# A change to a kernel

A Trainium2 kernel in raw Bass. Each change is traced through the code before it is run; then its result is given, and at the end why.

## The inputs

From the reference program:

~~~python
D_MODEL = 1024
BATCH = 1
SEQ = 512
DEPTH = 1
N_META = 16
BLOCK = 128
PAD = BLOCK - N_META
CHUNK = 64
HG_HEADS = D_MODEL // 128
HG_DK = 128
HG_DV = 128
HG_KDIM = HG_HEADS * HG_DK
HG_WIDTH = HG_HEADS * HG_DV
DA_HEADS = D_MODEL // 128
DA_D = 64
DA_WIDTH = DA_HEADS * 2 * DA_D
ROPE_DIM = DA_D // 4
ROPE_THETA = 500000.0
EPS = 1e-6
PROJ_SIZES = (HG_KDIM, HG_KDIM, HG_WIDTH, HG_WIDTH,
              DA_WIDTH, DA_WIDTH, DA_WIDTH, DA_WIDTH, D_MODEL, D_MODEL)
PROJ_WIDTH = sum(PROJ_SIZES)
kernel_name = "hgrn2_diffattn_gated_hybrid"
_drawn_inputs = setup_inputs
def setup_inputs(seed: int = 0) -> dict:
    key = jax.random.key(seed)
    ks = jax.random.split(key, 14)
    f32 = jnp.float32
    nrm = lambda k, shape, s: jax.random.normal(k, shape, f32) * s
    return {
        "x": nrm(ks[0], (BATCH, SEQ, D_MODEL), 1.0),
        "meta_tokens": nrm(ks[1], (N_META, D_MODEL), 1.0),
        "norm_g": 1.0 + nrm(ks[2], (DEPTH, D_MODEL), 0.02),
        "w_in": nrm(ks[3], (DEPTH, D_MODEL, PROJ_WIDTH), D_MODEL ** -0.5),
        "hg_lb_logits": nrm(ks[4], (DEPTH + 1, HG_KDIM), 0.5),
        "hg_norm_g": 1.0 + nrm(ks[5], (DEPTH, HG_DV), 0.02),
        "da_lambda": nrm(ks[6], (DEPTH, 4, DA_D), 0.1),
        "da_norm_g": 1.0 + nrm(ks[7], (DEPTH, 2 * DA_D), 0.02),
        "w_branch_a": nrm(ks[8], (DEPTH, HG_WIDTH, D_MODEL), HG_WIDTH ** -0.5),
        "w_branch_b": nrm(ks[9], (DEPTH, DA_WIDTH, D_MODEL), DA_WIDTH ** -0.5),
        "w_out": nrm(ks[10], (DEPTH, D_MODEL, D_MODEL), D_MODEL ** -0.5),
        "final_g": 1.0 + nrm(ks[11], (D_MODEL,), 0.02),
    }
def setup_inputs(seed=0):
    import zlib
    import numpy as np
    out = dict(_drawn_inputs(seed))
    spreads = {}
    factors = {'norm_g': 3.44, 'hg_norm_g': 8.0, 'da_norm_g': 8.0, 'final_g': 2.827}
    for name, (base, spread) in spreads.items():
        noise = np.random.default_rng([zlib.crc32(name.encode()), seed]).standard_normal(out[name].shape)
        drawn = base * np.exp(spread * noise) if base else spread * noise
        out[name] = __import__('jax').numpy.asarray(drawn.astype(out[name].dtype))
    for name, factor in factors.items():
        out[name] = (out[name] * factor).astype(out[name].dtype)
    return out
~~~

## The kernel

This version passes the check below. Parts that the changes do not touch are left out, as marked.

~~~python
from dataclasses import dataclass
import numpy as np
import concourse.bass as bass
from concourse import mybir
F32 = mybir.dt.float32
F32R = mybir.dt.float32r
BF16 = mybir.dt.bfloat16
U8 = mybir.dt.uint8
ALU = mybir.AluOpType
ACT = mybir.ActivationFunctionType
AX = mybir.AxisListType
P = 128
D = 1024
SEQ = 512
META = 16
TOK = META + SEQ
KT = D // P
HEADS = D // P
CH = SEQ // P
NT = CH + 1
# ... lines 21 to 27 left out
HUGE = 3e38
LEVELS = [1 << i for i in range(7)]
# ... lines 30 to 32 left out
UNIT = 1024
BLK = 512
SLOTS = 7
UNIT_SLOTS = 4
SLOT_OF = (0, 2, 3, 1)
SETS = 2
UNITS = 4
PARTS = 7
# ... lines 41 to 53 stand in the diff
HEAD_PAIRS = PAIRS_A_HEAD * HEADS - 2
ALL_PAIRS = HEAD_PAIRS + GATES
B0 = UNITS_END + PARTS * ALL_PAIRS + PART_ORDER.index(4) + 1
# ... lines 57 to 61 left out
Y_BANKS = ((1, 0, 2, 3), (4, 5, 6, 7))
OUT_BANKS = ((1, 4, 0, 5), (2, 6, 3, 7))
SLOTS_FIRST = 8 * UNITS + 4 * PARTS - 2
SLOTS_A_HEAD = 2 * PARTS * PAIRS_A_HEAD
HG_STEPS = ["l1", "l2", "l4", "l8", "l16", "l32", "l64", "keys", "values", "sums", "out", "turn"]
AT_STEPS = ["s0", "s1", "values", "t0", "s2", "a0", "t1", "a1", "t2", "s3", "a2", "t3", "a3", "turn"]
# ... lines 68 to 93 stand in the diff
    bias = np.zeros((P, SEQ), np.float32)
    bias[:, SEQ - P:] = np.where(k <= q, np.float32(0), np.float32(NEG))
    masks = np.zeros((P, len(LEVELS), 2, 2, P // 2), np.uint8)
# ... lines 97 to 112 left out
def build(nc, x, meta_tokens, norm_g, w_in, lb_logits, hg_norm_g, da_lambda, da_norm_g,
# ... lines 114 to 118 left out
        return nc.alloc_sbuf_tensor_at(name, shape, dt, offset=offset), offset + (size + 31) // 32 * 32
# ... lines 120 to 126 left out
    w_sum, o = at("w_sum", [P, SETS, BLK], F32, o)
    w_hi, o = at("w_hi", [P, UNIT_SLOTS, UNIT], F32R, o)
    w_lo, o = at("w_lo", [P, UNIT_SLOTS, UNIT], F32R, o)
# ... lines 130 to 145 left out
    kT, o = at("kT", [P, TOK], F32, o)
# ... lines 147 to 159 left out
    on = st
# ... lines 161 to 192 left out
    taken = [0]
# ... lines 194 to 199 left out
    ss, ms, rstd, half_neg, ss2 = (cols(NT) for _ in range(5))
    nb, l_1, l_2, e_l = (cols(CH) for _ in range(4))
    nb_meta, r_2, c_2 = cols(2), cols(1), cols(1)
    ps = nc.alloc_psum_tensor("ps", [P, 8, 512], F32)
    def bank(i):
        return ps[:, i, :]
    B_CHAIN, B_OUT, B_S, B_T, B_A = (1, 3), 3, 4, 6, 7
    PAIR = ps[:, 0:2, 0:TOK // 2]
    def level_bank(e):
        return B_T if e % 2 else B_A
    sem = nc.alloc_semaphore
    ident_in, norm_in, meta_in, rows_ready, tables_in = (sem(n) for n in (
        "ident_in", "norm_in", "meta_in", "rows_ready", "tables_in"))
    x_loaded = [sem(f"x_loaded{i}") for i in range(CH)]
    xres_loaded = sem("xres_loaded")
    left_stored, right_stored = sem("left_stored"), sem("right_stored")
# ... lines 216 to 230 stand in the diff
    t1_sum, t3_sum, t_hi_ready, t_ready = sem("t1_sum"), sem("t3_sum"), sem("t_hi_ready"), sem("t_ready")
    t2_sum, t4_sum = sem("t2_sum"), sem("t4_sum")
    oahi_ready, oalo_ready = sem("oahi_ready"), sem("oalo_ready")
    v_pre, a_pre, g_pre, pe_pre = sem("v_pre"), sem("a_pre"), sem("g_pre"), sem("pe_pre")
    x_half = sem("x_half")
    u_ready_hi, u_ready_lo = sem("u_ready_hi"), sem("u_ready_lo")
# ... lines 237 to 240 left out
    k_ready, lvl_ready, lvl_taken = sem("k_ready"), sem("lvl_ready"), sem("lvl_taken")
    hg_done, at_done = sem("hg_done"), sem("at_done")
    ktok_ready, va_ready, st_ready = sem("ktok_ready"), sem("va_ready"), sem("st_ready")
    vb_ready = sem("vb_ready")
    rotated, rothi_ready = sem("rotated"), sem("rothi_ready")
    o_squared, ms_ready, rstd_ready, on_ready, og_ready = (sem(n) for n in (
        "o_squared", "ms_ready", "rstd_ready", "on_ready", "og_ready"))
    rope_ready, gate_ready, th_ready = sem("rope_ready"), sem("gate_ready"), sem("th_ready")
    meta_scored, scores_seen = sem("meta_scored"), sem("scores_seen")
    nb_ready, exp_done, p_ready, pT_ready = sem("nb_ready"), sem("exp_done"), sem("p_ready"), sem("pT_ready")
# ... lines 251 to 260 stand in the diff
        return blk(a, PART_ORDER.index(j))
    def raw_at(r):
        return w_raw[:, r, :]
    def part_src(pr, j):
        a_1, a_2 = raw_at(2 * pr.set), raw_at(2 * pr.set + 1)
        return (a_1[:, 0:BLK], w_sum[:, pr.set, :], a_2[:, 0:BLK], a_1[:, BLK:], a_2[:, BLK:], a_1[:, 0:BLK],
                a_1[:, BLK:])[j]
    def sets_done(pr):
        return 16 * (pr.loads - 2)
# ... lines 270 to 278 stand in the diff
            act.wait_ge(w_used, free)
        act.activation(w_hi[:, slot, :], raw_at(r), ACT.Copy).then_inc(hi_ready, 1)
        if negate:
            act.activation(w_lo[:, slot, :], raw_at(r), ACT.Copy, scale=-1.0).then_inc(unit_neg, 1)
# ... lines 283 to 294 stand in the diff
                act.wait_ge(s3_added[pr.set], sets_done(pr))
            elif j == 4:
                act.wait_ge(late_loaded[pr.set], sets_done(pr))
# ... lines 298 to 322 stand in the diff
    def backwards(a, k):
        return walk(a[:, k, :], META + HALF + P - 1, (P, CH // 2), (-1, P))
# ... lines 325 to 328 left out
    def hg(h, step):
        return HG * (h + 1) + HG_STEPS.index(step) + 1
    def atn(h, step):
        return AT * (h + 1) + AT_STEPS.index(step) + 1
# ... lines 333 to 343 left out
    with block:
        @block.sync
        def _(sp):
            def load(r, src):
                sp.dma_start(raw_at(r), src.rearrange("u p n -> p (u n)")).then_inc(w_loaded[r], 16)
# ... lines 349 to 361 stand in the diff
                half_columns(h, cols[1], 2 * pr.set + 1, 1).then_inc(late_loaded[pr.set], 16)
            def load_set(pr, h, cols):
                base_21(pr, h, cols)
                columns(h, cols[0], 2 * pr.set)
                half_columns(h, cols[1], 2 * pr.set + 1, 0).then_inc(w_loaded[2 * pr.set + 1], 16)
                half_columns(h, cols[1], 2 * pr.set + 1, 1).then_inc(late_loaded[pr.set], 16)
# ... lines 368 to 374 left out
            def loads_of_head(h, last):
                for p in range(PAIRS_A_HEAD):
                    before = pair_of(h, p - 2) if p >= 2 else pair_of(h - 1, p + 2)
# ... lines 378 to 419 left out
            for n in range(GATES):
                before = gate_pair(n - 2) if n >= 2 else pair_of(HEADS - 1, n + 2)
                load_pair(gate_pair(n), before, n + 2, (GA, GB))
            sp.dma_start(g_fin[:, :], final_g.rearrange("(a n) -> a n", a=1).to_broadcast([P, D])) \
                .then_inc(xres_loaded, 16)
# ... lines 425 to 432 stand in the diff
                load(u % 4, (w_branch_a, w_branch_b)[j][d:d + 1, :, :])
            for half in range(2):
                for c in range(4):
                    u = BRANCH_UNITS + 4 * half + c
                    sp.wait_ge(lo_ready, LOWS_OPENED + u - 3)
# ... lines 438 to 447 left out
        def _(pool):
# ... lines 449 to 461 left out
            def add_s3(pr):
                r = 2 * pr.set
                pool.wait_ge(w_loaded[r], 16 * pr.loads)
                pool.wait_ge(w_loaded[r + 1], 16 * pr.loads)
                pool.sem_inc(adds_begun, 1)
                pool.dma_start(raw_at(r + 1)[:, 0:BLK], raw_at(r)[:, 0:BLK], accum_op=ALU.add) \
                    .then_inc(s3_added[pr.set], 16)
            def add_s1(pr):
                pool.wait_ge(base_loaded[pr.set], sets_done(pr))
                pool.wait_ge(late_loaded[pr.set], sets_done(pr))
                pool.sem_inc(adds_begun, 1)
# ... lines 473 to 518 stand in the diff
            pool.drain()
            for t in range(CH):
                pool.wait_ge(o_ms, t + 1)
                pool.tensor_tensor(rstd[:, t:t + 1], ms[:, t:t + 1], half_neg[:, 0:1], ALU.pow).then_inc(o_rstd, 1)
        @block.tensor
        def _(pe):
# ... lines 525 to 558 left out
            def section(s, slot, ks):
                for k in ks:
                    w = tuple(a[:, slot, k * P:(k + 1) * P] for a in (w_hi, w_lo))
                    if s in (0, 1, 4):
                        for b in range(2):
                            last = three(recurrent_out(s, b), w, recurrent_in(s, b, k), k == 0 and (s, b) != (1, 1),
# ... lines 565 to 588 left out
            def part(pr, j, half, meta):
# ... lines 590 to 604 left out
                for k in (2 * half, 2 * half + 1):
# ... lines 606 to 615 left out
                    last = three(dst, w, rhs, j in (0, 1) and k == 0, k == KT // 2 - 1)
# ... lines 617 to 633 left out
            def half_section(s, half):
                pe.wait_ge(lo_ready, s + 1)
                pe.wait_ge(u_ready_lo, (3, NT)[half])
                for k in range(KT):
                    last = three(recurrent_out(s, half), tuple(a[:, s + 3 & 3, k * P:(k + 1) * P] for a in (w_hi, w_lo)),
# ... lines 639 to 657 left out
                section(s, s + 3 & 3, range(KT))
            def level(h, e):
# ... lines 660 to 665 stand in the diff
                    mm.then_inc(hg_done, 1)
                    return
                pe.wait_ge(lvl_ready, 7 * h + e - 1)
                if e > 3:
                    pe.wait_ge(lvl_taken, 7 * h + e - 2)
# ... lines 671 to 704 left out
            def outputs(h):
# ... lines 706 to 708 left out
                for c in range(CH):
                    dst = bank(B_OUT)[:, c * P:(c + 1) * P]
                    pe.matmul(dst, aa[:, c, :], v_a[:, c, :], start=c == 0, stop=False, skip_group_check=True)
                    mm = pe.matmul(dst, qq[:, c * P:(c + 1) * P], st[:, c, :], start=False, stop=True, skip_group_check=True)
                mm.then_inc(hg_done, 1)
            def turn(h, branch, b, done):
                pe.wait_ge(on_ready, 2 * h + 1 + branch)
                for c in range(CH):
                    dst = bank(b)[:, c * P:(c + 1) * P]
                    mm = pe.transpose(dst[:, ::-1] if branch == 0 and c >= CH // 2 else dst, on[:, c, :], ident[:, :])
                mm.then_inc(done, 1)
            def scores(h, b):
                if b == 0:
                    pe.wait_ge(rope_ready, h + 1)
                    pe.wait_ge(lvl_taken, 7 * h + 1)
# ... lines 724 to 813 left out
            def head(h, last):
                for t in range(SLOTS_A_HEAD):
                    p, step = t // (2 * PARTS), t % (2 * PARTS)
                    j = PART_ORDER[step // 2]
                    if j != 4:
                        pr = pair_of(h, p)
                    else:
                        pr = pair_of(h, p - 1) if p > 0 else pair_of(h - 1, PAIRS_A_HEAD - 1)
                    part(pr, j, step % 2, not last or p < 2)
                    mixers(h, t, HG_AT, AT_AT)
# ... lines 824 to 884 left out
        def _(act):
# ... lines 886 to 969 left out
            def save_p1(pr):
                act.wait_ge(w_used, used(pr, 1))
                act.wait_ge(c22_out, pr.q)
                act.activation(p_1[:, :], bank(2)[:, 0:HALF], ACT.Copy).then_inc(p1_saved, 1)
            def save_p50(pr):
                act.wait_ge(w_used, used(pr, 5))
                act.wait_ge(c12_out, pr.q)
                act.activation(p_50[:, :], chain_of(pr), ACT.Copy).then_inc(p50_saved, 1)
            def seed(pr, normed=None):
                act.wait_ge(w_used, used(pr, 0))
                if normed is not None:
                    act.wait_ge(on_ready, normed)
                if not (isinstance(pr.q, int) and pr.q < 2):
                    act.wait_ge(c21_taken, pr.q - 1)
                act.activation(chain_of(pr), bank(0)[:, META:META + HALF], ACT.Copy, scale=-1.0) \
                    .then_inc(seeded, 1)
# ... lines 986 to 999 left out
            def f_of(h):
                hcol = bass.ds(h, 1)
                act.activation(f[:, :], kk[:, :], ACT.Identity, scale=f_mul[:, hcol], bias=f_add[:, hcol])
                act.activation(kk[:, :], kk[:, :], ACT.Identity, scale=f_neg[:, hcol], bias=f_mul[:, hcol]) \
                    .then_inc(f_ready, 1)
            def square(h, branch, b, done, step):
# ... lines 1006 to 1011 stand in the diff
                for comp in range(2):
                    e, at_nb = (e1, e2)[comp][:, b % 2, 0:n], 2 * (b % 2) + comp
                    act.activation(e, e, ACT.Exp, bias=nb[:, at_nb:at_nb + 1], scale=-1.0,
                                   accum_out=(l_1, l_2)[comp][:, b:b + 1]).then_inc(exp_done, 1)
            def probs_out(h, b):
                act.wait_ge(at_done, atn(h, f"t{b}"))
                if b == 0:
                    act.activation(v_b[0:META, CH, :], bank(B_T)[0:META, 256:256 + P], ACT.Copy)
                act.activation(pT[:, 0:b + 1, :].rearrange("p j q -> p (j q)"), bank(B_T)[:, 0:(b + 1) * P], ACT.Copy)
                act.activation(pT[0:META, CH, :], bank(B_T if b < CH - 1 else B_A)[0:META, 3 * P:], ACT.Copy) \
                    .then_inc(pT_ready, 1)
# ... lines 1023 to 1050 left out
            def c_21(h, p, last):
# ... lines 1052 to 1064 left out
            def tanh_z(h, branch):
                q = pair_of(h, branch).q
                act.wait_ge(c21_taken, q + 1)
                act.wait_ge(c22_out, q + 1)
                act.wait_ge(gate_ready, 2 * h + 2 + branch)
                act.activation(th_z[:, :], (gate_a, gate_b)[branch][:, :], ACT.Tanh, scale=0.5).then_inc(th_ready, 1)
# ... lines 1071 to 1082 left out
            def first_head():
                p_2, p_3, p_4 = pair_of(0, 2), pair_of(0, 3), pair_of(1, 0)
# ... lines 1085 to 1092 left out
                t_high(2, t3_sum, 3)
                exps(0, 0)
# ... lines 1095 to 1101 stand in the diff
                take_first(7)
                probs_out(0, 0)
# ... lines 1104 to 1112 left out
                part_hi(act, p_3, 5)
                probs_out(0, 1)
# ... lines 1115 to 1120 stand in the diff
                part_hi(act, p_3, 6)
                part_hi(act, p_4, 0)
# ... lines 1123 to 1128 left out
                probs_out(0, 3)
                part_hi(act, p_4, 5)
# ... lines 1131 to 1208 stand in the diff
            head(HEADS - 1, True)
            def branch_hi(u):
# ... lines 1211 to 1217 left out
            def split_hi(branch, e):
                hi, full = ((oa_hi, oa), (ob_hi, ob))[branch]
                act.activation(hi[:, 2 * e:2 * e + 2, :], full[:, 2 * e:2 * e + 2, :], ACT.Copy).then_inc(oahi_ready, 1)
            for n in range(GATES):
# ... lines 1222 to 1228 stand in the diff
                    part_hi(act, more, 0)
# ... lines 1230 to 1239 stand in the diff
                if more:
                    part_hi(act, more, 3)
# ... lines 1242 to 1247 stand in the diff
            gate_21(KT - 1, gate_pair(GATES - 1))
            gate_rest(KT - 1, gate_pair(GATES - 1))
# ... lines 1250 to 1280 left out
        def _(dve):
# ... lines 1282 to 1449 left out
            def head(h, last):
# ... lines 1451 to 1459 left out
                def c_22(p, before=False):
# ... lines 1461 to 1473 left out
                def c_12(p):
# ... lines 1475 to 1492 left out
                def gate(branch):
                    dve.wait_ge(th_ready, 2 * h + 1 + branch)
                    dve.wait_ge(og_ready, 2 * h + 1 + branch)
                    g = (gate_a, gate_b)[branch][:, :]
                    z = bank(2) if isinstance(h, int) and h == 0 else g
                    dve.scalar_tensor_tensor(g, th_z[:, :], 1.0, z, ALU.add, ALU.mult).then_inc(gate_ready, 1)
                first_products = ps[:, B_S:B_S + 2, 0:384].rearrange("p b (c t) -> p b c t", c=2)
                def next_level(m):
                    chained()
                    if m > 1:
                        dve.wait_ge(lvl_taken, 7 * h + LEVELS.index(m))
                    dve.wait_ge(hg_done, hg(h, f"l{m}"))
                    n = HALF // m
                    after = walk(t_of[m], 1, (n - 1, 2), (2, n // 2), (0, m))
                    ahead = walk(t_of[m], 0, (n + 1, 2), (2, n // 2), (0, m))
                    tk = t_of[m].rearrange("p (b two) -> p b two", two=2)
# ... lines 1509 to 1523 left out
                def take_level(e):
# ... lines 1525 to 1538 left out
                def step_level(e):
                    next_level(LEVELS[e - 1])
                    take_level(e)
                def norm_sum(branch):
                    if branch == 1:
                        mark(dve.scalar_tensor_tensor(e_l, l_1, EPS, l_1, ALU.mult, ALU.mult))
                    dve.wait_ge(o_squared, 2 * h + branch + 1)
                    chain(dve.tensor_reduce(ss[:, 0:CH], sq[:, :, :], AX.X, ALU.add))
                    if branch == 0:
                        dve.tensor_scalar(ms[:, 0:CH], ss[:, 0:CH], 1.0 / P, EPS, ALU.mult, ALU.add) \
                            .then_inc(ms_ready, 1)
# ... lines 1550 to 1560 stand in the diff
                    dve.wait_ge(gate_ready, 2 * h + 3 + branch)
                    dve.scalar_tensor_tensor(out_h, bank((B_S, B_T)[branch]), (gain_a, gain_b)[branch],
                                             (gate_a, gate_b)[branch][:, :], ALU.mult, ALU.mult) \
                        .then_inc(og_ready, 1)
                def swap_pairs(t):
                    swap = [i + 8 if i < 8 else i - 8 if i < 16 else i for i in range(32)]
                    mark(dve.stream_shuffle(shuf[:, 0:t.shape[1]], t, swap))
# ... lines 1568 to 1575 left out
                def rotated_lo(n):
                    dve.wait_ge(rothi_ready, 2 * h + n + 1)
                    return dve.tensor_tensor((kT_lo, qT_lo)[n][:, :], (kT, qT)[n][:, :],
                                             (kT_hi, qT_hi)[n][:, :].bitcast(F32), ALU.subtract)
                def masked(b):
# ... lines 1581 to 1584 left out
                    first = [HUGE, HUGE]
# ... lines 1586 to 1594 left out
                    for comp in range(2):
                        at_nb = 2 * (b % 2) + comp
                        ins = dve.tensor_tensor_reduce(
# ... lines 1598 to 1600 left out
                def probs(b):
                    n = n_keys(b)
                    p1, p2 = e1[:, b % 2, 0:n], e2[:, b % 2, 0:n]
                    dve.wait_ge(exp_done, 8 * h + 2 * b + 2)
                    chain(dve.reciprocal(r_2, l_2[:, b:b + 1]))
                    chain(dve.scalar_tensor_tensor(c_2, l_1[:, b:b + 1], neg_lam, r_2, ALU.mult, ALU.mult))
                    dve.scalar_tensor_tensor(p1, p2, c_2, p1, ALU.mult, ALU.add).then_inc(p_ready, 1)
                p_0, p_1_, p_2, p_3 = (pair_of(h, p) for p in range(PAIRS_A_HEAD))
                p_4 = pair_of(h + 1, 0)
# ... lines 1610 to 1618 stand in the diff
                def states():
                    dve.wait_ge(hg_done, hg(h, "sums"))
                    chain(dve.tensor_copy(st[:, 0, :], bank(B_A)[:, 0:P]))
                    for c in range(CH - 1):
                        ins = dve.scalar_tensor_tensor(st[:, c + 1, :], st[:, c, :], t_of[128][:, c:c + 1],
                                                       bank(B_A)[:, (c + 1) * P:(c + 2) * P], ALU.mult, ALU.add)
                        if c < CH - 2:
# ... lines 1626 to 1631 stand in the diff
                    swap_pairs(kT[:, :])
                    t3_hi()
                    step_level(1)
                    turn_pairs(kT[:, :], 0)
                    add_pairs(kT[:, :]).then_inc(rotated, 1)
# ... lines 1637 to 1668 left out
                    probs(2)
                    part_lo(dve, p_3, 1)
# ... lines 1671 to 1679 stand in the diff
                    part_lo(dve, p_3, 6)
                    part_lo(dve, p_4, 0)
                    sum_2(dve, p_4)
                    part_lo(dve, p_4, 1)
                    opening(h + 1, mark, chain)
# ... lines 1685 to 1763 stand in the diff
                else:
                    steady()
                assert count[0] <= OWN, count
                if count[0] < OWN:
                    dve.sem_inc(dve_own, OWN - count[0])
# ... lines 1769 to 1774 left out
            def split_lo(branch, e):
                lo, full, hi = ((oa_lo, oa, oa_hi), (ob_lo, ob, ob_hi))[branch]
                two = slice(2 * e, 2 * e + 2)
                dve.wait_ge(oahi_ready, 4 * branch + e + 1)
                dve.tensor_tensor(lo[:, two, :], full[:, two, :], hi[:, two, :].bitcast(F32), ALU.subtract) \
                    .then_inc(oalo_ready, 1)
            for n in range(GATES):
                pr = gate_pair(n)
# ... lines 1783 to 1789 stand in the diff
                    part_lo(dve, more, 0)
                    sum_2(dve, more)
# ... lines 1792 to 1877 left out
~~~

## The check

Each version is built for the chip and then run in the instruction-level simulator with its race detector on. The run must end, and the outputs must be finite and agree with the reference within bounds. A version can fail by a data race, a semaphore race, a deadlock, NaN or inf, wrong values, a read of memory that it has not written, or a refusal by the build. The simulator fills memory that was never written with NaN and refuses most reads of bytes that still belong to an earlier tile. The race detector takes semaphore waits and drains, with what follows from them, as order. Queue order serves between TensorE's matmuls and transposes, except in the row-tile case below; on another engine it does not order a compute instruction's write after an earlier compute instruction's read, whatever the distance. It also counts as data races, when nothing orders them, two engines on one PSUM bank and 32-partition quadrant, reads included; two matmuls from different row tiles of one tiling mode into one bank and quadrant; and two Pool instructions in which different Q7 cores both read or both write the same 16 partitions, the cores being counted from each operand's start partition. A wait on an engine's compute instruction covers its earlier compute instructions. Most reads of SBUF or PSUM bytes last written under another tensor's name are refused, padding included.

## Change 1, to the kernel above

~~~diff
--- before.py
+++ after.py
@@ -41,13 +41,9 @@
 PAIRS = ((HI, HZ), (AV, AZ), (HF, HQ), (AK, AQ))
 PAIRS_A_HEAD = len(PAIRS)
 PART_ORDER = (0, 1, 4, 5, 3, 6, 2)
-HI_ORDER = (0, 1, 4, 5, 3, 2, 6)
 T_ORDER = (1, 5, 2, 4)
-BY_VECTOR = ((0, 1, 5, 2, 6), (0, 1, 5, 6), (0, 1, 5, 6), (0, 1, 5, 2, 6))
-LOWS_A_HEAD = sum(len(b) for b in BY_VECTOR)
-LOWS_IN = [sum(len(b) for b in BY_VECTOR[:p]) for p in range(PAIRS_A_HEAD)]
-NEGS_A_HEAD = PARTS * PAIRS_A_HEAD - LOWS_A_HEAD
-NEGS_IN = [PARTS * p - LOWS_IN[p] for p in range(PAIRS_A_HEAD)]
+BY_VECTOR = (0, 1, 5, 6)
+BY_DMA = (3, 2, 4)
 FIRST = 2 * UNITS
 UNITS_END = FIRST + 2 * UNITS
 GATES = KT - 2
@@ -68,26 +64,17 @@
 HG, AT = len(HG_STEPS), len(AT_STEPS)
 FIRST_HG_AT = dict(zip(HG_STEPS, (2, 7, 11, 14, 17, 20, 23, 26, 30, 33, 36, 47)))
 FIRST_AT_AT = dict(zip(AT_STEPS, (21, 21, 30, 33, 33, 36, 37, 40, 41, 43, 45, 50, 52, 57)))
-HG_AT = dict(zip(HG_STEPS, (3, 7, 10, 13, 17, 20, 23, 27, 29, 31, 35, 43)))
-AT_AT = dict(zip(AT_STEPS, (14, 14, 28, 30, 31, 33, 34, 36, 38, 40, 41, 47, 49, 55)))
+HG_AT = dict(zip(HG_STEPS, (2, 7, 11, 14, 18, 22, 25, 28, 30, 33, 35, 52)))
+AT_AT = dict(zip(AT_STEPS, (26, 26, 28, 33, 33, 35, 35, 37, 37, 39, 42, 46, 48, 55)))
 @dataclass(frozen=True)
 class Pair:
     q: object
     set: int
     loads: object
-    by_vector: tuple
-    lows: object
-    negs: object
-    thirds: object
 def pair_of(h, p):
-    return Pair(PAIRS_A_HEAD * h - 2 + p, p % 2, 2 * h + 2 + p // 2, BY_VECTOR[p],
-                LOWS_A_HEAD * h - LOWS_IN[2] + LOWS_IN[p], NEGS_A_HEAD * h - NEGS_IN[2] + NEGS_IN[p], 2 * h + p - 2)
+    return Pair(PAIRS_A_HEAD * h - 2 + p, p % 2, 2 * h + 2 + p // 2)
 def gate_pair(n):
-    if n == 0:
-        return pair_of(HEADS, 0)
-    first = pair_of(HEADS, 1)
-    return Pair(HEAD_PAIRS + n, n % 2, 2 * HEADS + 2 + n // 2, BY_VECTOR[0], first.lows + len(BY_VECTOR[0]) * (n - 1),
-                first.negs + (PARTS - len(BY_VECTOR[0])) * (n - 1), 0)
+    return Pair(HEAD_PAIRS + n, n % 2, 2 * HEADS + 2 + n // 2)
 def constants():
     ident = np.eye(P, dtype=np.float32)
     q, k = np.arange(P)[:, None], np.arange(P)[None, :]
@@ -216,15 +203,18 @@
     w_loaded = [sem(f"w_loaded{i}") for i in range(2 * SETS)]
     slot_free = sem("slot_free")
     hi_ready, lo_ready, w_used = sem("hi_ready"), sem("lo_ready"), sem("w_used")
-    sums, pair_hi, pair_lo = sem("sums"), sem("pair_hi"), sem("pair_lo")
+    sum2_made, sum4_made = sem("sum2_made"), sem("sum4_made")
+    pair_hi = {j: sem(f"pair_hi{j}") for j in range(PARTS)}
+    pair_lo = {j: sem(f"pair_lo{j}") for j in BY_VECTOR}
+    part_neg = {j: sem(f"part_neg{j}") for j in BY_DMA}
     late_loaded = [sem(f"late_loaded{i}") for i in range(SETS)]
     base_loaded = [sem(f"base_loaded{i}") for i in range(SETS)]
     s1_added = [sem(f"s1_added{i}") for i in range(SETS)]
     s3_added = [sem(f"s3_added{i}") for i in range(SETS)]
     adds_begun = sem("adds_begun")
-    unit_neg, part_neg = sem("unit_neg"), sem("part_neg")
+    unit_neg = sem("unit_neg")
     unit_added = [sem(f"unit_added{i}") for i in range(3)]
-    part_added = {j: sem(f"part_added{j}") for j in (2, 3, 4)}
+    part_added = {j: sem(f"part_added{j}") for j in BY_DMA}
     seeded, p1_saved, p50_saved = sem("seeded"), sem("p1_saved"), sem("p50_saved")
     c11_taken, c12_out, c21_taken, c22_out = sem("c11_taken"), sem("c12_out"), sem("c21_taken"), sem("c22_out")
     f_ready, k_tanh, g_tanh = sem("f_ready"), sem("k_tanh"), sem("g_tanh")
@@ -251,10 +241,8 @@
     y_taken, m_sum, mhi_ready, mlo_ready = (sem(n) for n in ("y_taken", "m_sum", "mhi_ready", "mlo_ready"))
     o_done, o_taken, o_sq, o_half, o_gained, o_ms, o_rstd, y_left, y_right = (sem(n) for n in (
         "o_done", "o_taken", "o_sq", "o_half", "o_gained", "o_ms", "o_rstd", "y_left", "y_right"))
-    def turn_of(pr, j, order):
-        return PARTS * pr.q + order.index(j) + 1 + (PARTS if j == 4 else 0)
     def used(pr, j):
-        return UNITS_END + turn_of(pr, j, PART_ORDER)
+        return UNITS_END + PARTS * pr.q + PART_ORDER.index(j) + 1 + (PARTS if j == 4 else 0)
     def blk(a, i):
         return a[:, i // 2, i % 2 * BLK:(i % 2 + 1) * BLK]
     def part_at(a, j):
@@ -270,9 +258,7 @@
     def chain_of(pr):
         return bank(B_CHAIN[pr.set])[:, 0:HALF]
     def low_done(pr, j):
-        if j in pr.by_vector:
-            return pair_lo, pr.lows + pr.by_vector.index(j) + 1
-        return part_added[j], 16 * (pr.thirds + 1 if j == 2 else pr.q + 1)
+        return (pair_lo[j], pr.q + 1) if j in BY_VECTOR else (part_added[j], 16 * (pr.q + 1))
     def unit_hi(act, r, loads, slot, free, negate=False):
         act.wait_ge(w_loaded[r], 16 * loads)
         if free is not None:
@@ -283,12 +269,12 @@
     def unit_lo(eng, n, r, slot, ready):
         eng.wait_ge(hi_ready, n)
         eng.tensor_tensor(w_lo[:, slot, :], raw_at(r), w_hi[:, slot, :].bitcast(F32), ALU.subtract).then_inc(ready, 1)
-    def hi_made(pr, j):
-        return 2 if isinstance(pr.q, int) and (pr.q, j) == (0, 1) else 1
     def part_hi(act, pr, *js):
         for j in js:
-            if j in (5, 6):
-                act.wait_ge(sums, 2 * pr.q + j - 4)
+            if j == 5:
+                act.wait_ge(sum2_made, pr.q + 1)
+            elif j == 6:
+                act.wait_ge(sum4_made, pr.q + 1)
             elif j == 1:
                 act.wait_ge(s1_added[pr.set], sets_done(pr))
             elif j == 2:
@@ -298,25 +284,25 @@
             else:
                 act.wait_ge(w_loaded[2 * pr.set], 16 * pr.loads)
             act.wait_ge(w_used, used(pr, j) - PARTS)
-            act.activation(part_at(w_hi, j), part_src(pr, j), ACT.Copy).then_inc(pair_hi, hi_made(pr, j))
-            if j not in pr.by_vector:
-                act.activation(part_at(w_lo, j), part_src(pr, j), ACT.Copy, scale=-1.0).then_inc(part_neg, 1)
+            act.activation(part_at(w_hi, j), part_src(pr, j), ACT.Copy).then_inc(pair_hi[j], 1)
+            if j in BY_DMA:
+                act.activation(part_at(w_lo, j), part_src(pr, j), ACT.Copy, scale=-1.0).then_inc(part_neg[j], 1)
     def part_lo(dve, pr, *js):
         for j in js:
-            dve.wait_ge(pair_hi, turn_of(pr, j, HI_ORDER))
+            dve.wait_ge(pair_hi[j], pr.q + 1)
             dve.tensor_tensor(part_at(w_lo, j), part_src(pr, j), part_at(w_hi, j).bitcast(F32), ALU.subtract) \
-                .then_inc(pair_lo, 1)
+                .then_inc(pair_lo[j], 1)
     def sum_2(dve, pr):
         dve.wait_ge(s1_added[pr.set], sets_done(pr))
         dve.wait_ge(s3_added[pr.set], sets_done(pr))
         dve.wait_ge(*low_done(pr, 0))
         a_11 = raw_at(2 * pr.set)[:, 0:BLK]
-        dve.tensor_tensor(a_11, w_sum[:, pr.set, :], a_11, ALU.add).then_inc(sums, 1)
+        dve.tensor_tensor(a_11, w_sum[:, pr.set, :], a_11, ALU.add).then_inc(sum2_made, 1)
     def sum_4(dve, pr):
         dve.wait_ge(*low_done(pr, 3))
-        dve.wait_ge(sums, 2 * pr.q + 1)
+        dve.wait_ge(sum2_made, pr.q + 1)
         a_1 = raw_at(2 * pr.set)
-        dve.tensor_tensor(a_1[:, BLK:], a_1[:, 0:BLK], a_1[:, BLK:], ALU.add).then_inc(sums, 1)
+        dve.tensor_tensor(a_1[:, BLK:], a_1[:, 0:BLK], a_1[:, BLK:], ALU.add).then_inc(sum4_made, 1)
     def walk(t, at_e, *dims):
         return bass.AP(t.tensor, t.offset + at_e, [list(t.ap[0])] + [list(d) for d in dims])
     HALF = SEQ // 2
@@ -349,13 +335,12 @@
             def columns(h, col, r):
                 load(r, w_in[bass.ds(h + col // P, 1), :, :])
             def load_pair(pr, before, h, cols):
-                sp.wait_ge(pair_lo, before.lows + len(before.by_vector))
+                sp.wait_ge(pair_lo[6], before.q + 1)
                 sp.sem_inc(slot_free, 1)
                 base_21(pr, h, cols)
                 columns(h, cols[0], 2 * pr.set)
-                if 2 not in before.by_vector:
-                    sp.wait_ge(part_added[2], 16 * (before.thirds + 1))
-                    sp.sem_inc(slot_free, 1)
+                sp.wait_ge(part_added[2], 16 * (before.q + 1))
+                sp.sem_inc(slot_free, 1)
                 half_columns(h, cols[1], 2 * pr.set + 1, 0).then_inc(w_loaded[2 * pr.set + 1], 16)
                 sp.wait_ge(part_added[4], 16 * (before.q + 1))
                 sp.sem_inc(slot_free, 1)
@@ -425,8 +410,9 @@
             for u, (d, j) in enumerate(ORDER):
                 if u < 4:
                     before = gate_pair(GATES - 2 + u // 2)
-                    sp.wait_ge(pair_lo, before.lows + len(before.by_vector))
+                    sp.wait_ge(pair_lo[6], before.q + 1)
                     if u % 2 == 1:
+                        sp.wait_ge(part_added[2], 16 * (before.q + 1))
                         sp.wait_ge(part_added[4], 16 * (before.q + 1))
                 else:
                     sp.wait_ge(lo_ready, LOWS_OPENED + u - 3)
@@ -473,46 +459,61 @@
                 pool.dma_start(w_sum[:, pr.set, :], raw_at(2 * pr.set + 1)[:, BLK:], accum_op=ALU.add) \
                     .then_inc(s1_added[pr.set], 16)
             def add_part(pr, j):
-                by_pool = [i for i in (3, 2, 4) if i not in pr.by_vector]
-                pool.wait_ge(part_neg, pr.negs + by_pool.index(j) + 1)
+                pool.wait_ge(part_neg[j], pr.q + 1)
                 pool.sem_inc(adds_begun, 1)
                 pool.dma_start(part_at(w_lo, j), part_src(pr, j), accum_op=ALU.add).then_inc(part_added[j], 16)
             def rstd_pow(n):
                 pool.wait_ge(ms_ready, n)
                 pool.tensor_tensor(rstd[:, 0:CH], ms[:, 0:CH], half_neg[:, 0:CH], ALU.pow).then_inc(rstd_ready, 1)
-            def window(pr, after, ahead, n=None):
-                if pr is not None:
+            def head(h):
+                p_0, p_1_, p_2, p_3 = (pair_of(h, p) for p in range(PAIRS_A_HEAD))
+                for pr, after, ahead in ((p_0, p_1_, p_2), (p_1_, p_2, p_3)):
                     add_part(pr, 4)
-                if after is not None:
                     add_part(after, 3)
-                if ahead is not None:
                     add_s3(ahead)
-                if after is not None and 2 not in after.by_vector:
                     add_part(after, 2)
-                if n is not None:
-                    rstd_pow(n)
-                if ahead is not None:
                     add_s1(ahead)
-            def head(h):
-                window(pair_of(h, 0), pair_of(h, 1), pair_of(h, 2))
-                window(pair_of(h, 1), pair_of(h, 2), pair_of(h, 3))
-                window(pair_of(h, 2), pair_of(h, 3), pair_of(h + 1, 0), 2 * h + 1)
-                window(pair_of(h, 3), pair_of(h + 1, 0), pair_of(h + 1, 1), 2 * h + 2)
+                second_half_of(h)
+            def second_half_of(h):
+                p_2, p_3, p_4, p_5 = (pair_of(h, 2), pair_of(h, 3), pair_of(h + 1, 0), pair_of(h + 1, 1))
+                add_part(p_2, 4)
+                rstd_pow(2 * h + 1)
+                add_s3(p_4)
+                add_part(p_3, 3)
+                add_s1(p_4)
+                add_part(p_3, 2)
+                add_part(p_3, 4)
+                rstd_pow(2 * h + 2)
+                add_part(p_4, 3)
+                add_s3(p_5)
+                add_part(p_4, 2)
+                add_s1(p_5)
             add_unit(0, 1, 1)
             add_unit(1, 2, 2)
             add_unit(2, 3, 3)
-            add_s3(pair_of(0, 2))
-            add_s1(pair_of(0, 2))
-            window(None, pair_of(0, 2), pair_of(0, 3))
-            window(pair_of(0, 2), pair_of(0, 3), pair_of(1, 0), 1)
-            window(pair_of(0, 3), pair_of(1, 0), pair_of(1, 1), 2)
+            p_2, p_3 = pair_of(0, 2), pair_of(0, 3)
+            add_s3(p_2)
+            add_s1(p_2)
+            add_part(p_2, 3)
+            add_s3(p_3)
+            add_part(p_2, 2)
+            add_s1(p_3)
+            second_half_of(0)
             with pool.Fori(0, HEADS - 1) as i:
                 head(i + 1)
             for n in range(GATES):
-                window(gate_pair(n), gate_pair(n + 1) if n + 1 < GATES else None,
-                       gate_pair(n + 2) if n + 2 < GATES else None)
-            for r in range(2, 5):
-                pool.wait_ge(part_added[r], 16 * (ALL_PAIRS if r > 2 else 2 * HEADS - 1))
+                pr, after, ahead = (gate_pair(n + i) if n + i < GATES else None for i in range(3))
+                add_part(pr, 4)
+                if after:
+                    add_part(after, 3)
+                if ahead:
+                    add_s3(ahead)
+                if after:
+                    add_part(after, 2)
+                if ahead:
+                    add_s1(ahead)
+            for j in BY_DMA:
+                pool.wait_ge(part_added[j], 16 * ALL_PAIRS)
             for r in range(SETS):
                 pool.wait_ge(s3_added[r], sets_done(gate_pair(GATES - SETS + r)))
                 pool.wait_ge(s1_added[r], sets_done(gate_pair(GATES - SETS + r)))
@@ -660,6 +661,7 @@
                 dst = bank(level_bank(e))
                 if e == 1:
                     pe.wait_ge(k_ready, h + 1)
+                    pe.wait_ge(og_ready, 2 * h + 1)
                     for c in range(CH):
                         mm = pe.matmul(ps[:, B_S + c // 2, (c % 2) * 192:(c % 2 + 1) * 192],
                                        kk[:, META + c * P:META + (c + 1) * P], q_1[:, c, :], start=True, stop=True)
@@ -1006,6 +1008,13 @@
                 act.wait_ge(done, step)
                 act.activation(sq[:, :, :].rearrange("p c d -> p (c d)"), bank(b), ACT.Square) \
                     .then_inc(o_squared, 1)
+            def norm(h, branch, b):
+                act.wait_ge(rstd_ready, 2 * h + branch + 1)
+                if branch == 1:
+                    act.wait_ge(hg_done, hg(h, "turn"))
+                for c in range(CH):
+                    ins = act.activation(on[:, c, :], bank(b)[:, c * P:(c + 1) * P], ACT.Copy, scale=rstd[:, c:c + 1])
+                ins.then_inc(on_ready, 1)
             def exps(h, b):
                 act.wait_ge(nb_ready, 4 * h + b + 1)
                 n = n_keys(b)
@@ -1095,7 +1104,7 @@
                 keys_out(0)
                 exps(0, 1)
                 take_first(6)
-                part_hi(act, p_2, 5, 3)
+                part_hi(act, p_2, 3, 5)
                 values_out(0, B_T, v_b, at_done, atn(0, "values"), vb_ready)
                 values_out(0, B_A, v_a, hg_done, hg(0, "values"), va_ready)
                 part_hi(act, p_2, 2)
@@ -1115,6 +1124,7 @@
                 c_11(0, 2, False)
                 part_hi(act, p_3, 3)
                 probs_out(0, 2)
+                norm(0, 0, B_OUT)
                 part_hi(act, p_3, 2)
                 seed(p_3, 1)
                 k_rest(0)
@@ -1131,78 +1141,78 @@
                 c_11(0, 3, False)
                 part_hi(act, p_4, 3)
                 square(0, 1, B_A, at_done, atn(0, "a3"))
+                part_hi(act, p_4, 2)
+                norm(0, 1, B_A)
             def head(h, last):
                 p_0, p_1_, p_2, p_3 = (pair_of(h, p) for p in range(PAIRS_A_HEAD))
                 p_4 = pair_of(h + 1, 0)
-                part_hi(act, p_0, 2)
                 seed(p_0)
+                part_hi(act, p_1_, 0)
                 rotated_hi(h, 0)
                 part_hi(act, p_0, 6)
-                part_hi(act, p_1_, 0)
                 save_p1(p_0)
+                part_hi(act, p_0, 4)
                 part_hi(act, p_1_, 1)
+                save_p50(p_0)
                 c_21(h - 1, 3, False)
-                part_hi(act, p_0, 4)
-                save_p50(p_0)
-                part_hi(act, p_1_, 5)
                 c_11(h, 0, last)
+                part_hi(act, p_1_, 3, 5, 2)
+                seed(p_1_)
+                part_hi(act, p_2, 0)
+                save_p1(p_1_)
+                part_hi(act, p_1_, 6, 4)
+                c_21(h, 0, last)
+                save_p50(p_1_)
+                tanh_z(h, 0)
                 rotated_hi(h, 1)
-                part_hi(act, p_1_, 3)
-                part_hi(act, p_1_, 2)
-                seed(p_1_)
-                part_hi(act, p_1_, 6)
-                part_hi(act, p_2, 0)
-                exps(h, 0)
-                save_p1(p_1_)
                 part_hi(act, p_2, 1)
-                exps(h, 1)
-                c_21(h, 0, last)
-                part_hi(act, p_1_, 4)
-                tanh_z(h, 0)
-                save_p50(p_1_)
-                part_hi(act, p_2, 5)
                 c_11(h, 1, last)
-                part_hi(act, p_2, 3)
+                part_hi(act, p_2, 3, 2)
                 keys_out(h)
-                part_hi(act, p_2, 2)
                 values_out(h, B_T, v_b, at_done, atn(h, "values"), vb_ready)
                 seed(p_2)
+                exps(h, 0)
                 values_out(h, B_A, v_a, hg_done, hg(h, "values"), va_ready)
+                part_hi(act, p_2, 5)
+                exps(h, 1)
+                c_21(h, 1, last)
+                part_hi(act, p_2, 6)
+                save_p1(p_2)
                 probs_out(h, 0)
-                part_hi(act, p_2, 6)
+                part_hi(act, p_2, 4)
                 part_hi(act, p_3, 0)
-                save_p1(p_2)
+                save_p50(p_2)
+                exps(h, 2)
+                square(h, 0, B_OUT, hg_done, hg(h, "out"))
                 part_hi(act, p_3, 1)
-                c_21(h, 1, last)
-                part_hi(act, p_2, 4)
-                exps(h, 2)
                 probs_out(h, 1)
+                part_hi(act, p_3, 5)
                 tanh_z(h, 1)
-                save_p50(p_2)
-                part_hi(act, p_3, 5)
                 c_11(h, 2, last)
+                probs_out(h, 2)
                 part_hi(act, p_3, 3)
-                square(h, 0, B_OUT, hg_done, hg(h, "out"))
-                probs_out(h, 2)
-                part_hi(act, p_3, 2)
+                norm(h, 0, B_OUT)
                 if not last:
                     k_rest(h)
+                exps(h, 3)
+                part_hi(act, p_3, 2)
                 seed(p_3, 2 * h + 1)
-                part_hi(act, p_3, 6)
                 part_hi(act, p_4, 0)
                 save_p1(p_3)
-                exps(h, 3)
+                part_hi(act, p_3, 6)
+                probs_out(h, 3)
+                part_hi(act, p_3, 4)
                 part_hi(act, p_4, 1)
                 c_21(h, 2, last)
                 if last:
                     gate_rest(0, p_2)
-                part_hi(act, p_3, 4)
+                square(h, 1, B_A, at_done, atn(h, "a3"))
                 save_p50(p_3)
-                probs_out(h, 3)
                 part_hi(act, p_4, 5)
                 c_11(h, 3, last)
                 part_hi(act, p_4, 3)
-                square(h, 1, B_A, at_done, atn(h, "a3"))
+                norm(h, 1, B_A)
+                part_hi(act, p_4, 2)
             first_head()
             with act.Fori(0, HEADS - 2) as i:
                 head(i + 1, False)
@@ -1222,7 +1232,6 @@
                 pr = gate_pair(n)
                 before = gate_pair(n - 1) if n > 0 else pair_of(HEADS - 1, 3)
                 more = gate_pair(n + 1) if n + 1 < GATES else None
-                part_hi(act, pr, 2)
                 seed(pr)
                 part_hi(act, pr, 6)
                 if more:
@@ -1230,10 +1239,10 @@
                 save_p1(pr)
                 if more:
                     part_hi(act, more, 1)
+                part_hi(act, pr, 4)
                 gate_21(n + 1, before)
-                part_hi(act, pr, 4)
+                save_p50(pr)
                 gate_rest(n + 1, before)
-                save_p50(pr)
                 if more:
                     part_hi(act, more, 5)
                 gate_11(n + 2, pr)
@@ -1242,6 +1251,7 @@
                     if n < 4:
                         act.wait_ge(og_ready, 2 * HEADS + 2)
                         split_hi(0, n)
+                    part_hi(act, more, 2)
                 else:
                     for u in range(3):
                         branch_hi(u)
@@ -1550,11 +1560,6 @@
                     else:
                         dve.scalar_tensor_tensor(ms[:, 0:CH], ss[:, 0:CH], 1.0 / P, e_l, ALU.mult, ALU.add) \
                             .then_inc(ms_ready, 1)
-                def norm(branch, b):
-                    dve.wait_ge(rstd_ready, 2 * h + branch + 1)
-                    r = rstd[:, 0:CH].rearrange("p (c a) -> p c a", a=1).to_broadcast([P, CH, P])
-                    dve.tensor_tensor(on[:, :, :], bank(b).rearrange("p (c d) -> p c d", c=CH), r,
-                                      ALU.mult).then_inc(on_ready, 1)
                 def gated(branch):
                     dve.wait_ge(*((hg_done, hg(h, "turn")) if branch == 0 else (at_done, atn(h, "turn"))))
                     out_h = (oa, ob)[branch][:, bass.ds(h, 1), :].rearrange("p a t -> p (a t)")
@@ -1610,9 +1615,6 @@
                 def key_meta():
                     chained()
                     dve.tensor_tensor(kk[:, 0:META - 1], kk[:, 0:META - 1], to_end[:, 0:META - 1], ALU.mult)
-                def k_given():
-                    dve.wait_ge(c11_taken, pair_of(h - 1, 3).q + 1)
-                    dve.wait_ge(c12_out, pair_of(h - 1, 3).q + 1)
                 def q_given():
                     dve.wait_ge(c21_taken, pair_of(h - 1, 3).q + 1)
                     dve.wait_ge(c22_out, pair_of(h - 1, 3).q + 1)
@@ -1626,6 +1628,11 @@
                             chain(ins)
                         else:
                             ins.then_inc(st_ready, 1)
+                def next_keys():
+                    dve.wait_ge(c11_taken, pair_of(h, 3).q + 1)
+                    dve.wait_ge(c12_out, pair_of(h, 3).q + 1)
+                    key_meta()
+                    swap_pairs(kT[:, :])
                 def first():
                     dve.wait_ge(sec_taken, UNITS)
                     key_meta()
@@ -1671,9 +1678,7 @@
                     c_12(2)
                     part_lo(dve, p_3, 5)
                     masked(3)
-                    norm(0, B_OUT)
                     c_22(2)
-                    part_lo(dve, p_3, 2)
                     sum_4(dve, p_3)
                     gated(0)
                     probs(3)
@@ -1685,79 +1690,80 @@
                     part_lo(dve, p_4, 5)
                     c_12(3)
                     norm_sum(1)
-                    norm(1, B_A)
+                    next_keys()
                     gated(1)
                 def steady():
                     c_22(3, True)
-                    k_given()
-                    key_meta()
-                    swap_pairs(kT[:, :])
-                    part_lo(dve, p_0, 2)
                     sum_4(dve, p_0)
                     turn_pairs(kT[:, :], 0)
-                    step_level(1)
+                    next_level(1)
                     add_pairs(kT[:, :]).then_inc(rotated, 1)
                     part_lo(dve, p_0, 6)
-                    part_lo(dve, p_1_, 0)
+                    part_lo(dve, p_1_, 0, 1)
+                    next_level(2)
+                    take_level(1)
                     sum_2(dve, p_1_)
+                    rotated_lo(0)
+                    take_level(2)
                     q_given()
-                    part_lo(dve, p_1_, 1)
+                    next_level(4)
                     swap_pairs(qT[:, :])
-                    step_level(2)
+                    c_12(0)
+                    c_22(0)
+                    take_level(3)
+                    part_lo(dve, p_1_, 5)
+                    next_level(8)
                     turn_pairs(qT[:, :], META)
-                    rotated_lo(0)
+                    sum_4(dve, p_1_)
+                    take_level(4)
+                    next_level(16)
+                    part_lo(dve, p_1_, 6)
                     add_pairs(qT[:, :]).then_inc(rotated, 1)
-                    part_lo(dve, p_1_, 5)
-                    step_level(3)
-                    c_12(0)
+                    take_level(5)
+                    next_level(32)
+                    part_lo(dve, p_2, 0)
                     rotated_lo(1).then_inc(rope_ready, 1)
-                    c_22(0)
-                    step_level(4)
+                    take_level(6)
+                    next_level(64)
+                    part_lo(dve, p_2, 1)
+                    take_level(7)
+                    c_12(1)
+                    c_22(1)
                     masked(0)
                     masked(1)
-                    sum_4(dve, p_1_)
-                    part_lo(dve, p_1_, 6)
-                    part_lo(dve, p_2, 0)
                     sum_2(dve, p_2)
-                    step_level(5)
-                    part_lo(dve, p_2, 1)
+                    gate(0)
+                    sum_4(dve, p_2)
                     probs(0)
+                    part_lo(dve, p_2, 5)
                     probs(1)
-                    gate(0)
-                    part_lo(dve, p_2, 5)
-                    step_level(6)
-                    c_12(1)
-                    step_level(7)
-                    c_22(1)
-                    sum_4(dve, p_2)
+                    states()
+                    masked(2)
                     part_lo(dve, p_2, 6)
                     part_lo(dve, p_3, 0)
                     sum_2(dve, p_3)
-                    masked(2)
+                    probs(2)
                     part_lo(dve, p_3, 1)
-                    states()
+                    norm_sum(0)
+                    part_lo(dve, p_3, 5)
                     gate(1)
-                    part_lo(dve, p_3, 5)
-                    probs(2)
-                    norm_sum(0)
                     c_12(2)
                     masked(3)
                     c_22(2)
-                    norm(0, B_OUT)
-                    part_lo(dve, p_3, 2)
+                    probs(3)
                     sum_4(dve, p_3)
-                    gated(0)
-                    part_lo(dve, p_3, 6)
                     part_lo(dve, p_4, 0)
                     sum_2(dve, p_4)
-                    probs(3)
+                    part_lo(dve, p_3, 6)
                     part_lo(dve, p_4, 1)
+                    norm_sum(1)
                     if not last:
                         opening(h + 1, mark, chain)
-                    norm_sum(1)
                     part_lo(dve, p_4, 5)
+                    gated(0)
                     c_12(3)
-                    norm(1, B_A)
+                    if not last:
+                        next_keys()
                     gated(1)
                 if isinstance(h, int) and h == 0:
                     first()
@@ -1783,7 +1789,6 @@
                 before = gate_pair(n - 1) if n > 0 else pair_of(HEADS - 1, 3)
                 more = gate_pair(n + 1) if n + 1 < GATES else None
                 c22(before, gates_at(n + 1)[1][:, HALF:])
-                part_lo(dve, pr, 2)
                 sum_4(dve, pr)
                 part_lo(dve, pr, 6)
                 if more:
~~~

### Trace

1. The hunks, in order.
- Constants: `HI_ORDER` and the low counts go. `BY_VECTOR = (0, 1, 5, 6)` and `BY_DMA = (3, 2, 4)` now hold for every pair.
- Slot tables `HG_AT` and `AT_AT` change. `Pair` loses its counters.
- Semaphores: `sum2_made` and `sum4_made` replace `sums`. `pair_hi`, `pair_lo` and `part_neg` become one per part.
- `low_done`, `part_hi`, `part_lo`, `sum_2` and `sum_4` follow those names.
- SP: `load_pair` and the first four branch units wait for `pair_lo[6]`, `part_added[2]` and `part_added[4]`.
- Pool: a new order of accumulating DMAs and `rstd_pow`. The end waits for `16 * ALL_PAIRS` on each part.
- PE: level 1 waits for `og_ready` at `2 * h + 1`.
- ACT: `norm` moves here from DVE (writes `on`, reads banks 3 and 7). The head and gate orders change.
- DVE: `norm` and `k_given` go, `next_keys` comes, and `steady` is reordered with `next_level` and `take_level` called apart.

2. Do the per-part counts fit? `pair_of(0, 2)` has q = 0, so the first hi of part j makes `pair_hi[j]` 1, and `part_lo` waits for `pr.q + 1` = 1. Head 1 pair 0 has q = 2 and waits for 3. `gate_pair(0)` has q = `HEAD_PAIRS` = 30, and `pair_of(8, 0)` also has q = 30. Its set is 0 and its loads 18, as before. `ALL_PAIRS` = 36, so the end waits are 576 on each of the three. The counts fit.

3. Is each part 2 now issued once by ACT and added once by Pool? In the steady head ACT negates p0.4, p1.3, p1.2, p1.4, p2.3, p2.2, p2.4, p3.3, p3.2, p3.4, p4.3, p4.2. Pool adds in exactly that order, with `add_s3`, `add_s1` and `rstd_pow` between. At the gates ACT gives pr.4, more.3, more.2 and Pool takes pr.4, after.3, after.2. Part 2 of pair 30 comes from the last head as p_4. Nothing is missing.

4. Can the loads starve? Pair p_2 is loaded after p_0's parts 6, 2 and 4. Pool performs p_0's part 4 first, then p_1's 3, before `add_s3(p_2)`. ACT reaches `part_hi(act, p_2, 1)` only after p1.3 and p1.2, which Pool needs before `add_s1(p_2)`. That chain is free of a cycle.

5. `norm` on ACT writes `on`, and `on = st`. Does PE still read `st`? The chain is hg "out", `square`, `o_squared`, `norm_sum(0)`, `ms_ready`, `rstd_pow`, `rstd_ready`, then `norm`. "out" is the last reader of `st`, so the write is ordered. Branch 1 also waits for `hg(h, "turn")`, the reader of the first `on`. `states()` of the next head waits for "sums", issued on PE after both turns, and the Trainium skill's TensorE page says matmuls complete in program order. The operands are fp32 PSUM in, SBUF out, with a [P, 1] scale, which is legal on ScalarE.

6. Bank 3 is also the chain of p_3. `norm(h, 0, B_OUT)` precedes `seed(p_3, 2 * h + 1)`, whose wait for `on_ready` closes the write after read. In steady heads PE's slot 48 follows the seed.

7. `gated(0)` now comes late, after the next head's opening. Could PE's level 1 of the next head overwrite bank 4 under it? The final wait `2 * HEADS + 2` gives `og_ready` an initial 2, so `2 * h + 1` in head h is `gated(0)` of head h - 1. The added wait covers exactly that. For h = 0 the wait for 1 is already met.

8. Is the end of a head free of a cycle? `gated(0)` waits for hg "turn" at slot 52, whose inputs are p3.6 (lows made before `norm_sum(1)`) and `on_ready`. `norm(h, 1)` waits for that turn and for `rstd_ready` at `2 * h + 2`, fed by `norm_sum(1)`, which precedes `gated(0)`. `next_keys` waits for `c11_taken` and `c12_out` of p_3, both issued before. No cycle appears in the printed parts. The bodies of `c_11` and `opening` are left out.

9. Now `steady` with levels apart. The order is `next_level(1)`, `part_lo(p_1_, 0, 1)`, `next_level(2)`, `take_level(1)`, `sum_2`, `rotated_lo(0)`, `take_level(2)`, `next_level(4)`, `take_level(3)`, `next_level(8)`, `take_level(4)`, and so on. `next_level` holds:
`if m > 1: dve.wait_ge(lvl_taken, 7 * h + LEVELS.index(m))`.
For m = 2 in head 1 that is 7 + 1 = 8. After head 0 there are seven takes, so `lvl_taken` is 7. Who gives the eighth?

10. The ACT head, the Pool head and the PE level show no increment of `lvl_taken`. Its PE uses fix its meaning. Level e > 3 waits for `7 * h + e - 2` before writing the bank that level e - 2 used, and `scores` waits for `7 * h + 1` before it writes bank 4, where level 1's products lie. So the value `7 * h + k` says that product k has been read out, which by name is `take_level(k)`. Its body is among the left-out lines. In `step_level` the take of level 1 always came before `next_level(2)`. In the changed order it stands behind the wait on the same in-order queue.

11. Could `next_level(1)` give the increment itself? Its tail is left out too, so this cannot be shut out. It would make the name and the bank reuse waits odd unless the product is read there. Under the natural reading DVE stops at head 1 on `lvl_taken` 8 with value 7. For m = 4 the wait is `7 * h + 2`, after `take_level(2)`, so the other levels are in order and only this one is inverted.

12. Remaining places. `key_meta` and the shuffle of `kT` run at the end of the previous head. Their result in `shuf` meets `turn_pairs` in the next head after the `OWN` top-up. The last head omits `next_keys`, which is right. `tanh_z(h, 0)` waits for `c22_out` of p_0, and DVE's `c_22(0)` stands behind the inverted level, so ACT would stop as well.

13. Weighing. The semaphore split, the Pool order and the `norm` move close. The inverted pair `next_level(2)`, `take_level(1)` leaves DVE waiting for its own later increment, on every schedule, from head 1 on, if `take_level` is the incrementer. The forecast is a hang; what remains for a pass is that the left-out bodies increment elsewhere.

Verdict before the run: it deadlocks (chance of passing: 35 in 100).

### Result

The version failed with a data race.

~~~text
PsumBankConflict: PSUM bank conflict (core 0): PE WRITE(ps) and the earlier DVE READ(ps) both use PSUM bank 4, partitions 0-31, and nothing orders them: the earlier instruction is DVE instruction #152 and engine PE is only synchronized with DVE instructions through #146.
Prior Instruction I-5373 : DVE TENSOR_TENSOR_REDUCE_ADD_MIN out=[dt.float32@e1_94_set+544:[[1056, 128], [1, 512]], dt.float32@small_67_set+103:[[128, 128], [1, 1]]] in=[dt.float32@ps_set+2048:[[4096, 128], [1, 512]], dt.float32@bias_75_set:[[512, 128], [1, 512]], dt.float32@small_67_set+117:[[128, 128], [1, 1]], -0.125] isa_opcode=174 verify=True op_name=TENSOR_TENSOR_REDUCE_ADD_MIN rd1_en=True subdim=0 shape=CustomDveShape.TTSS imm2=0.0 row=1 perf_max=0 stateful=False 
Current Instruction I-1368 :  PE Matmult wait:S[on_ready]>=1 out=[dt.float32@ps_set+2048:[[4096, 128], [1, 128]]] in=[dt.float32@ident_74_set:[[128, 128], [1, 128]], dt.float32@st_83_set:[[512, 128], [1, 128]]] start_tensor_calc=True stop_tensor_calc=True is_transpose=True tile_size=(128, 128) tile_position=(0, 0) 
~~~

## Trying a fix

The message sets PE's transpose, waiting `on_ready` >= 1 and writing `ps` at 2048 (bank 4), against DVE #152, a 512-column read of that bank; PE knows DVE only through #146. The output `e1` + 544 is 528 + 16, so the read is head 0's `masked(3)`. DVE's `norm(0, B_OUT)` stood behind `masked(3)`, so `on_ready` covered it. ACT's `norm(0, 0, B_OUT)` rests only on `norm_sum(0)` and Pool. The first head's turn is at slot 47, before t3 at 50; steady heads have t3 first, 46 before 52. `turn` must itself wait for the scores' last reader: `exps` shows `nb_ready` at 4 * h + 4. Separately, step 9's inversion likely hangs head 1, so `take_level(1)` goes first.

~~~diff
--- before.py
+++ after.py
@@ -716,4 +716,6 @@
             def turn(h, branch, b, done):
                 pe.wait_ge(on_ready, 2 * h + 1 + branch)
+                if branch == 0:
+                    pe.wait_ge(nb_ready, 4 * h + 4)
                 for c in range(CH):
                     dst = bank(b)[:, c * P:(c + 1) * P]
@@ -1701,6 +1703,6 @@
                     part_lo(dve, p_0, 6)
                     part_lo(dve, p_1_, 0, 1)
+                    take_level(1)
                     next_level(2)
-                    take_level(1)
                     sum_2(dve, p_1_)
                     rotated_lo(0)
~~~

`masked(3)` needs s3, slot 45 in the first head and 42 later, ahead of both turns, and stands before `gated(0)` on DVE, so the new wait closes no cycle. It covers both components' reads. The swapped levels restore the order of `step_level`. The remaining risk is a second fault that the early stop in head 0 hid, in the reordered heads or in left-out bodies, or a different place of the `nb_ready` increment. Chance of passing: 66 in 100.

The patched version passed the check.

The pass confirms the two hunks together; neither was run alone, nor the patched version on a chip. The wait orders the bank's real reuse, and is likely redundant in steady heads, where t3 comes first. That `masked` raises `nb_ready` and `take_level` raises `lvl_taken` is a guess, because the lines that would show it are left out. The swap gives up the early `next_level(2)`. Moving the first-head turn behind t3 in `FIRST_HG_AT` alone would likely hang: in `first()`, `gated(0)`, which waits for that turn, stands before `probs(3)`, whose result t3, by its name, transposes.

"`masked(3)` needs s3, slot 45 in the first head and 42 later": the tables give s3 43 and 39; 45 and 42 are a2.

"rests only on `norm_sum(0)` and Pool": ACT's queue also puts `norm(0, 0, B_OUT)` behind `probs_out(0, 2)`, which waits for t2; that does not reach `masked(3)`.

## Why change 1 failed

By the check, a wait on an engine's compute instruction covers that engine's earlier compute instructions. DVE's own `norm` behind `masked(3)` gave that cover until it moved. A chip would be exposed too: the Trainium skill's PSUM page says that overlapping accesses of two engines to one bank and quadrant raise `PSUM_COLLISION` and that the reads mostly return wrong data, and a transpose landing early replaces scores not yet read.

The trace in hindsight. Steps 5 and 7 missed it. Step 5 asked what `norm` writes (`on`, `st`) and not which earlier DVE work its `on_ready` had vouched for. Step 7 asked of bank 4 only whether "PE's level 1 of the next head" could overwrite it, never whether `turn` could. `gated` reads `B_S` for branch 0, so the turn writes there.

Step 13 was false where it said that the `norm` move closes: that move is what opened the race. The trace set neither `first()` nor the first-head slot tables against head 0's `turn` on bank 4, so the inverted levels were the only fault left to rank.

The hang of steps 9 to 11 would be a separate fault, in head 1, so it would come after this race. No run shows it: the failing run reports only head 0's race, and the patched version takes level 1 before `next_level(2)`. It stays no more than likely, since the increment of `lvl_taken` is left out.

To carry over. When an instruction that signals a semaphore moves to another engine, list every earlier access on its old engine that the semaphore's waiters relied on, PSUM bank reads included. Do this for the peeled first iteration with its own slot table as well as for the steady one.
